# A change to a kernel

A Trainium2 kernel in raw Bass. Each change is traced through the code before it is run; then its result is given, and at the end why.

## The inputs

From the reference program:

~~~python
D_MODEL = 1024
BATCH = 1
SEQ = 512
DEPTH = 1
RET_HEADS = 4
RET_QK_DIM = 128
RET_V_DIM = 256
RET_CHUNK = 128
RET_QK_WIDTH = RET_HEADS * RET_QK_DIM
RET_V_WIDTH = RET_HEADS * RET_V_DIM
ROPE_BASE = 10000.0
SGU_GROUPS = 4
SGU_GROUP_DIM = 256
SGU_CHUNK = 128
SGU_WIDTH = SGU_GROUPS * SGU_GROUP_DIM
IN_WIDTHS = (RET_QK_WIDTH, RET_QK_WIDTH, RET_V_WIDTH, RET_V_WIDTH, SGU_WIDTH, SGU_WIDTH, D_MODEL, D_MODEL)
IN_WIDTH = 7168
IN_SPLITS = (512, 1024, 2048, 3072, 4096, 5120, 6144)
PEER_HEADS = 8
PEER_N_KEYS = 128
PEER_N_EXPERTS = PEER_N_KEYS * PEER_N_KEYS
PEER_KEY_DIM = 256
PEER_HALF = PEER_KEY_DIM // 2
PEER_TOPK = 16
PEER_TOKEN_BLOCK = 128
N_MOD = 6
EPS = 1e-6
_first_inputs = first_inputs
_narrow_inputs = first_inputs
CHUNK = 64
GDN_HEADS = 4
GDN_DK = 128
GDN_DV = 128
CONV_W = 4
GLA_HEADS = 4
GLA_DK = 64
GLA_DV = 128
GLA_RANK = 16
GLA_NORMALIZER = 16.0
HGRN_HEADS = 4
HGRN_EXPAND = 128
HGRN_DV = 128
LB_FLOOR = 1e-30
N_EXPERTS = 16
N_GROUPS = 4
def setup_inputs(seed=0):
    out = dict(first_inputs(seed))
    for name, value in second_inputs(seed + 1).items():
        if name != "x":
            out[name + "_2"] = value
    for name, value in third_inputs(seed + 2).items():
        if name != "x":
            out[name + "_3"] = value
    return out
def setup_inputs(seed=0):
    import zlib
    import numpy as np
    out = dict(_drawn_inputs(seed))
    spreads = {}
    factors = {}
    for name, (base, spread) in spreads.items():
        noise = np.random.default_rng([zlib.crc32(name.encode()), seed]).standard_normal(out[name].shape)
        drawn = base * np.exp(spread * noise) if base else spread * noise
        out[name] = __import__('jax').numpy.asarray(drawn.astype(out[name].dtype))
    for name, factor in factors.items():
        out[name] = (out[name] * factor).astype(out[name].dtype)
    return out
~~~

## The kernel

This version passes the check below. Parts that the changes do not touch are left out, as marked.

~~~python
from collections import namedtuple
from contextlib import ExitStack, contextmanager
from itertools import chain, count
import numpy as np
import concourse.bass as bass
from concourse import mybir
F32 = mybir.dt.float32
U32 = mybir.dt.uint32
F32R = mybir.dt.float32r
ACT = mybir.ActivationFunctionType
ALU = mybir.AluOpType
AX = mybir.AxisListType
# ... lines 13 to 74 left out
    start, core.splits = core.splits, min(end, 2 * len(core.plan))
# ... lines 76 to 80 left out
def split_piece(nc, core, dve, c, half, cols=PIECE):
# ... lines 82 to 127 left out
def project(nc, core, name, xT, runs, kt=KD, loads=(), beside=None, aside=None, after=None, deferred=False):
# ... lines 129 to 319 left out
def project_along(nc, core, name, xT, runs, banks, side, kt=KD):
# ... lines 321 to 436 left out
def copy_transposed(nc, core, act, nf, dst, transposed, copied=None):
# ... lines 438 to 447 left out
def transpose(nc, core, name, src, dst, nf=KD):
# ... lines 449 to 459 left out
def row_stats(nc, core, dve, src, mv, width, groups, first=0):
# ... lines 461 to 474 left out
def inverse_root(nc, core, pool, v, eps, ready, done, number=0):
    pool.wait_ge(ready, number + 1)
    nc.gpsimd.tensor_scalar(v, v, eps, None, ALU.add).then_inc(done, 1)
    pool.wait_ge(done, 2 * number + 1)
    nc.gpsimd.tensor_tensor(v, v, core.minus_half[:, 0:v.shape[1], :], ALU.pow).then_inc(done, 1)
def norm(nc, core, name, src, dst, dstT, eps, rms, gain, shift, rows=()):
    with stage(nc, name, "rows_loaded", "var_ready", "root_ready", "scaled_ready", "centred", "gained", "normed", "transposed", "copied") as (
            block, rows_loaded, var_ready, root_ready, scaled_ready, centred, gained, normed, transposed, copied):
        mv = core.mv[:, 0:NT, :]
        last_done = normed if shift is None else gained
        @block.gpsimd
        def _(pool):
            for step in range(NT + 2):
                if step < NT:
                    inverse_root(nc, core, pool, mv[:, step:step + 1, 1:2], eps, var_ready, root_ready, step)
# ... lines 490 to 538 left out
def closing(nc, core, name, src, yT, how, x, h, eps, rms, gain, shift, loads=(), rows=()):
# ... lines 540 to 546 left out
    mv = core.mv[:, 0:NT, :]
    with stage(nc, name, "loaded", "rows_loaded", "turned", "raised", "lowered", "summed", "var_ready", "root_ready", "cast", "normed", "transposed", "copied") as (
# ... lines 549 to 627 left out
        def _(pool):
            for t in range(NT):
                inverse_root(nc, core, pool, mv[:, t:t + 1, 1:2], eps, var_ready, root_ready, t)
# ... lines 631 to 798 left out
    n, s, H = p.n, p.s, RET_HEADS
# ... lines 800 to 973 left out
        mv = core.mv[:, 24 + i:25 + i, :]
# ... lines 975 to 1008 left out
    n, s, H = p.n, p.s, RET_HEADS
# ... lines 1010 to 1017 left out
            dve.wait_ge(p.rotary_loaded, 32)
        dve.wait_ge(*p.freed(1, i))
        heads, to = heads_of(p.a[:, i, :]), heads_of(core.h[:, t, :])
        cos = p.cosine[:, t, :].unsqueeze(1).to_broadcast([P, 2 * H, 64])
        sin = p.sine[:, t, :].unsqueeze(1).to_broadcast([P, 2 * H, 64])
        a = ra.rearrange("p (h f) -> p h f", f=64)
        b = rb.rearrange("p (h f) -> p h f", f=64)
        nc.vector.tensor_tensor(to[:, :, 0, :], heads[:, :, 0, :], cos, ALU.mult)
        nc.vector.tensor_tensor(to[:, :, 1, :], heads[:, :, 0, :], sin, ALU.mult)
        nc.vector.tensor_tensor(a, heads[:, :, 1, :], sin, ALU.mult)
        nc.vector.tensor_tensor(b, heads[:, :, 1, :], cos, ALU.mult)
        dve.drain()
        nc.vector.tensor_tensor(to[:, :, 0, :], to[:, :, 0, :], a, ALU.subtract)
        nc.vector.tensor_tensor(to[:, :, 1, :], to[:, :, 1, :], b, ALU.add).then_inc(s.rotated, 1)
        dve.drain()
        yield
    dve.wait_ge(s.decay_loaded, 16)
    for h in range(H):
        if h and not p.alone:
            dve.wait_ge(s.summed, h)
        for tile, known in p.score_order:
            dve.wait_ge(s.scored, H if p.alone else len(p.score_order) * h + known)
            nc.vector.scalar_tensor_tensor(p.shares(h, tile, None), p.scores(h, tile), RET_QK_DIM ** -0.5, p.decay(h, tile),
                                           ALU.mult, ALU.mult).then_inc(s.weighted, 1)
        yield
    dve.wait_ge(s.kept_y, H)
    part = lambda g: p.a[:, g // H, (g % H) * RET_DV:(g % H + 1) * RET_DV]
    row_stats(nc, core, dve, part, core.mv[:, 0:n * H, :], RET_DV, n * H)
    dve.drain().then_inc(s.var_ready, 1)
    yield
    dve.wait_ge(s.root_ready, 2)
    for i, t in enumerate(p.tiles):
        for g in range(H * i, H * (i + 1)):
            nc.vector.tensor_scalar(part(g), part(g), core.mv[:, g, 0:1], core.mv[:, g, 1:2], ALU.subtract, ALU.mult)
        dve.drain()
        dve.wait_ge(s.gained, i + 1)
        nc.vector.tensor_tensor(p.a[:, i, :], p.a[:, i, :], core.x[:, t, :], ALU.mult).then_inc(s.normed, 1)
        yield
    for i in range(n):
        dve.wait_ge(*p.freed(11, i))
        row_stats(nc, core, dve, lambda g: p.sv(i), core.mv[:, 16 + i:17 + i, :], D, 1, 12 + 2 * i)
        dve.drain().then_inc(s.var_ready, 1)
        yield
    dve.wait_ge(s.ln_loaded, 32)
    for i in range(n):
        dve.wait_ge(s.root_ready, 2 * (2 + i))
        nc.vector.tensor_scalar(p.sv(i), p.sv(i), core.mv[:, 16 + i, 0:1], core.mv[:, 16 + i, 1:2], ALU.subtract, ALU.mult)
        dve.drain()
        nc.vector.tensor_tensor(p.sv(i), p.sv(i), p.ln_gain, ALU.mult)
        dve.drain()
        nc.vector.tensor_tensor(p.sv(i), p.sv(i), p.ln_shift, ALU.add).then_inc(s.svnormed, 1)
        yield
    dve.wait_ge(p.mixer_b_loaded, 16)
    for i in range(n):
        dve.wait_ge(s.mixed, i + 1)
        dve.wait_ge(*p.freed(13, i))
        for g in range(SGU_GROUPS):
            at = slice(g * SGU_DIM, (g + 1) * SGU_DIM)
            done = nc.vector.scalar_tensor_tensor(p.c[:, i, at], p.mixed_at(i, g), p.mixer_b[:, g:g + 1], p.c[:, i, at], ALU.add, ALU.mult)
        done.then_inc(s.gated, 1)
        yield
    if p.spread_dve is not None:
        yield from p.spread_dve(dve)
    if p.alone:
        return
    for i in range(n):
        lower(CLOSED, i, 0)
        lower(CLOSED, i, 1)
        yield
def mixer_pool_side(nc, core, pool, p):
    n, s, H = p.n, p.s, RET_HEADS
    def mask():
        pool.wait_ge(s.mixer_loaded, 16)
        nc.gpsimd.affine_select(out=p.mixer, in_=p.mixer, compare_op=ALU.is_ge, fill=0.0, base=0,
                                pattern=[[0, SGU_GROUPS], [1, P]], channel_multiplier=-1).then_inc(s.masked, 1)
    if p.alone:
# ... lines 1094 to 1104 stand in the diff
    for i in range(n):
        inverse_root(nc, core, pool, core.mv[:, 16 + i:17 + i, 1:2], 1e-6, s.var_ready, s.root_ready, 1 + i)
        yield
    for i in range(n):
        inverse_root(nc, core, pool, core.mv[:, 24 + i:25 + i, 1:2], 1e-6, s.var_ready, s.root_ready, 1 + n + i)
        yield
WARMING = 4
def first_rows(nc, core, d, mod, c_col, gain, plain_hT, ada_ring, wide, ada_landed, piece_landed):
    ring = over(nc, core.hT_whole, "ada_ring", [P, SLOTS, ADA_LINE])
    rows = mod[:, 0:2, :].rearrange("p a f -> p (a f)")
    mv = core.mv[:, 0:NT, :]
    h = core.h
    chunks = mixer_chunks(d)
    turned = lambda n: plain_hT[:, n // 2, 0, n % 2 * 4:n % 2 * 4 + 4, :]
    with stage(nc, "entry", "zeroed", "c_loaded", "bias_loaded", "gain_loaded", "silu_done", "used", "multiplied", "summed", "shift_ready",
               "rest_loaded", "squared", "root_ready", "centred", "normed", "transposed", "copied", *[f"landed{n}" for n in range(SLOTS)], *[f"x_loaded{t}" for t in range(NT)]) as (
                block, zeroed, c_loaded, bias_loaded, gain_loaded, silu_done, used, multiplied, summed, shift_ready,
                rest_loaded, squared, root_ready, centred, normed, transposed, copied, *loads):
        landed, x_loaded = loads[0:SLOTS], loads[SLOTS:]
        @block.sync
        def _(sp):
            for k in range(KD):
                if 2 <= k < NT + 2:
                    sp.dma_start(core.x[:, k - 2, :], d["x"][0, (k - 2) * P:(k - 1) * P, :]).then_inc(x_loaded[k - 2], 16)
                if k >= SLOTS:
                    sp.wait_ge(used, k - SLOTS + 1)
                sp.dma_start(ring[:, k % SLOTS, :], ada_lines(d, 0, k)).then_inc(landed[k % SLOTS], 16)
            for q in range(WIDE_SLOTS):
                n, half = ALONE_PIECES[q]
                sp.dma_start(wide[q].rearrange("p (k n) -> p k n", k=KD // 2), chunks[n][half]).then_inc(piece_landed[q], 16)
                if q < ADA_SLOTS:
                    sp.dma_start(ada_ring[q], ada_lines(d, *LATER_LINES[q])).then_inc(ada_landed[q], 16)
        @block.gpsimd
        def _(pool):
            nc.gpsimd.memset(mod[:, 0:2, :], 0.0).then_inc(zeroed, 1)
            nc.gpsimd.memset(mod[:, 2:6, :], 0.0).then_inc(zeroed, 1)
            for t in range(NT):
                pool.wait_ge(squared, t + 1)
                nc.gpsimd.tensor_scalar(mv[:, t:t + 1, 1:2], mv[:, t:t + 1, 1:2], 1.0 / D, 1e-6, ALU.mult, ALU.add).then_inc(root_ready, 1)
                pool.wait_ge(root_ready, 2 * t + 1)
                nc.gpsimd.tensor_tensor(mv[:, t:t + 1, 1:2], mv[:, t:t + 1, 1:2], core.minus_half[:, 0:1, :], ALU.pow).then_inc(root_ready, 1)
        @block.scalar
        def _(act):
            act.dma_start(c_col[:], d["c_col"]).then_inc(c_loaded, 16)
            act.wait_ge(zeroed, 1)
            act.dma_start(rows[0:1, :], d["b_ada"][:, 0:ADA_LINE]).then_inc(bias_loaded, 16)
            act.dma_start(gain, d["norm1_g"][0, :].partition_broadcast(P)).then_inc(gain_loaded, 16)
            act.wait_ge(c_loaded, 16)
            nc.scalar.activation(c_col[:], c_col[:], ACT.Silu).then_inc(silu_done, 1)
            act.wait_ge(zeroed, 2)
            act.dma_start(mod[0:1, 2:6, :].rearrange("p a f -> p (a f)"), d["b_ada"][:, ADA_LINE:]).then_inc(rest_loaded, 16)
            for t in range(NT):
                act.wait_ge(root_ready, 2 * t + 2)
                nc.scalar.activation(h[:, t, :], core.x[:, t, :], ACT.Copy, scale=mv[:, t, 1:2]).then_inc(centred, 1)
            for q in range(2):
                act.wait_ge(summed, q + 3)
                nc.scalar.copy(mod[:, 0, q * BANK:(q + 1) * BANK], core.ps[:, q, :]).then_inc(shift_ready, 1)
            for n in range(2 * NT):
                act.wait_ge(transposed, n + 1)
                nc.scalar.copy(turned(n), transposed_view(core, n)).then_inc(copied, 1)
            act.wait_ge(rest_loaded, 16)
        @block.tensor
        def _(pe):
            for t in range(NT):
                pe.wait_ge(x_loaded[t], 16)
                for _ in range(WARMING):
                    nc.tensor.matmul(core.ps[:, 7, :], core.ones[:], core.x[:, t, 0:BANK], start=True, stop=True)
            for n, q in enumerate((2, 3, 0, 1)):
                pe.wait_ge(multiplied, n // 2 + 1)
                nc.tensor.matmul(core.ps[:, q, :], core.ones[:], rows[:, q * BANK:(q + 1) * BANK], start=True, stop=True).then_inc(summed, 1)
            for t in range(NT):
                pe.wait_ge(normed, t + 1)
                transpose_tile(nc, core, t, KD, h, transposed)
        @block.vector
        def _(dve):
            def line(k):
                dve.wait_ge(landed[k % SLOTS], 16 * (k // SLOTS + 1))
                add_lines(nc, dve, rows, ring[:, k % SLOTS, :], c_col[:, k:k + 1]).then_inc(used, 1)
            def measure(t):
                dve.wait_ge(x_loaded[t], 16)
                nc.vector.tensor_tensor_reduce(out=h[:, t, :], in0=core.x[:, t, :], in1=core.x[:, t, :], scale=1.0, scalar=0.0, op0=ALU.mult,
                                               op1=ALU.add, accum_out=mv[:, t, 1:2]).then_inc(squared, 1)
            dve.wait_ge(silu_done, 1)
            dve.wait_ge(bias_loaded, 16)
            for k in range(KD - 1):
                line(k)
                if 2 <= k < NT + 2:
                    measure(k - 2)
            k = KD - 1
            dve.wait_ge(landed[k % SLOTS], 16 * (k // SLOTS + 1))
            for q in (1, 0):
                at = slice(q * D, (q + 1) * D)
                add_lines(nc, dve, rows[:, at], ring[:, k % SLOTS, at], c_col[:, k:k + 1]).then_inc(multiplied, 1)
            dve.wait_ge(gain_loaded, 16)
            for q in range(2):
                dve.wait_ge(summed, q + 1)
                at = slice(q * BANK, (q + 1) * BANK)
                nc.vector.scalar_tensor_tensor(mod[:, 1, at], core.ps[:, 2 + q, :], 1.0, gain[:, at], ALU.add, ALU.mult)
            dve.drain()
            dve.wait_ge(shift_ready, 2)
            for t in range(NT):
                dve.wait_ge(centred, t + 1)
                nc.vector.tensor_tensor(h[:, t, :], h[:, t, :], mod[:, 1, :], ALU.mult)
                dve.drain()
                nc.vector.tensor_tensor(h[:, t, :], h[:, t, :], mod[:, 0, :], ALU.add).then_inc(normed, 1)
PEER_HEADS, PEER_KEYS, TOPK = 8, 128, 16
PICKS = PEER_HEADS * TOPK
PAIRS = 2 * PEER_HEADS
LOWEST = -3.0e38
UNITS = 4
UNIT_HEADS = PEER_HEADS // UNITS
# ... lines 1216 to 1225 stand in the diff
NORM_PICKS = (8, 24, 26, 28, 30, 34, 46)
ROOT_PICKS = (24, 40)
def slot_order():
    order = [(0, 1, 2, 5, 6, 7)[n % 6] for n in range(NARROW_PICKS)] + [3, 4]
    while len(order) < WIDE_PICKS:
        order.append(order[-8])
    last = lambda slot: max(n for n in range(len(order)) if order[n] == slot)
    while len(order) < HEAD_PICKS + 5:
        order.append(min(range(5), key=last))
    order += [8, 5, 6, 9, 7, 10, 11, 12]
    while len(order) < TOTAL_PICKS:
        order.append(order[-SLOTS_UV])
    return order[0:TOTAL_PICKS]
PICK_SIGNALS = ("key_scored", "copied", "read", "shifted", "raised", "routed", "shared", "dotted", "activated", "weighed", "taken", "steps_ready", "x_kept")
class Picks:
    def __init__(self, nc, buffers):
        self.expert, self.sub_s, self.sub_i, self.sub_f, self.top_i, self.digit, self.digit_f, self.key_f, self.steps, self.total, self.gates, self.score, self.weight = buffers
        self.signals = [nc.alloc_semaphore(f"pick_{s}") for s in PICK_SIGNALS]
        (self.key_scored, self.copied, self.read, self.shifted, self.raised, self.routed, self.shared,
         self.dotted, self.activated, self.weighed, self.taken, self.steps_ready, self.x_kept) = self.signals
        self.arrived = [nc.alloc_semaphore(f"pick_arrived{b}") for b in range(SLOTS_UV)]
        self.slot_of = slot_order()
        self.turn_of = turns_before(self.slot_of)
        self.last_of = previous_in(self.slot_of)
        self.issued = 0
    def early_end(self, slot):
        return max(n + 1 for n in range(EARLY_PICKS) if self.slot_of[n] == slot)
    def first_after(self, taken):
        return min(n for n in range(TOTAL_PICKS) if self.last_of[n] is not None and self.last_of[n] >= taken)
def route(nc, dve, k, m, values, spare_keys, sums, spare_sums):
    H, K, Q = UNIT_HEADS, TOPK, UNIT_PICKS
    t, j = divmod(m, UNITS)
    top = k.gates[:, t % 2, H * j:H * (j + 1), :]
    cand = sums.rearrange("p h (i j) -> p h i j", i=K)
    def key_digit(a, op, by):
        nc.vector.tensor_single_scalar(k.digit[:], k.top_i[:].rearrange("p h k -> p (h k)"), by, op)
        dve.drain()
        nc.vector.tensor_copy(k.digit_f[:], k.digit[:])
        yield
        dve.drain()
        hit = cand.rearrange("p h i j -> p (h i) j")
        ids = k.sub_f[:].rearrange("p (h a) k -> p h a k", a=2)
        nc.vector.tensor_tensor(hit, k.steps[:].unsqueeze(1).to_broadcast([P, Q, K]),
                                k.digit_f[:].unsqueeze(2).to_broadcast([P, Q, K]), ALU.is_equal)
        yield
        dve.drain()
        nc.vector.tensor_tensor(cand, cand, ids[:, :, a, :].unsqueeze(2).to_broadcast([P, H, K, K]), ALU.mult)
        yield
        dve.drain()
        nc.vector.tensor_reduce(k.key_f[:, a, :], hit, AX.X, ALU.add)
        yield
        dve.drain()
    dve.wait_ge(k.copied, m + 1)
    for g in range(UNIT_PAIRS + 1):
        if g < UNIT_PAIRS:
            nc.vector.max(k.sub_s[:, g, 0:8], values(g))
        if g:
            nc.vector.max_index(k.sub_i[:, g - 1, 0:8], k.sub_s[:, g - 1, 0:8], values(g - 1))
            nc.vector.match_replace(spare_keys[:, g - 1, :], k.sub_s[:, g - 1, 0:8], values(g - 1), LOWEST)
        yield
        dve.drain()
    for g in range(UNIT_PAIRS + 1):
        if g < UNIT_PAIRS:
            nc.vector.max(k.sub_s[:, g, 8:16], spare_keys[:, g, :])
        if g:
            nc.vector.max_index(k.sub_i[:, g - 1, 8:16], k.sub_s[:, g - 1, 8:16], spare_keys[:, g - 1, :])
        yield
        dve.drain()
    nc.vector.tensor_copy(k.sub_f[:], k.sub_i[:])
    half = k.sub_s[:].rearrange("p (h a) k -> p h a k", a=2)
    nc.vector.tensor_tensor(cand, half[:, :, 0, :].unsqueeze(3).to_broadcast([P, H, K, K]),
                            half[:, :, 1, :].unsqueeze(2).to_broadcast([P, H, K, K]), ALU.add)
    yield
    dve.drain().then_inc(k.read, 1)
    for h in range(H):
        nc.vector.max(top[:, h, 0:8], sums[:, h, :])
    yield
    dve.drain()
    for h in range(H):
        nc.vector.max_index(k.top_i[:, h, 0:8], top[:, h, 0:8], sums[:, h, :])
        nc.vector.match_replace(spare_sums[:, h, :], top[:, h, 0:8], sums[:, h, :], LOWEST)
        yield
    dve.drain()
    for h in range(H):
        nc.vector.max(top[:, h, 8:16], spare_sums[:, h, :])
    yield
    dve.drain()
    for h in range(H):
        nc.vector.max_index(k.top_i[:, h, 8:16], top[:, h, 8:16], spare_sums[:, h, :])
    yield
    dve.drain()
    nc.vector.tensor_tensor(top[:, :, 1:K], top[:, :, 1:K], top[:, :, 0:1].to_broadcast([P, H, K - 1]), ALU.subtract)
    dve.drain()
    nc.vector.memset(top[:, :, 0:1], 0.0).then_inc(k.shifted, 1)
    yield
    yield from key_digit(0, ALU.logical_shift_right, 4)
    yield from key_digit(1, ALU.bitwise_and, K - 1)
    nc.vector.scalar_tensor_tensor(k.expert[:, t, Q * j:Q * (j + 1)], k.key_f[:, 0, :], float(PEER_KEYS), k.key_f[:, 1, :],
                                   ALU.mult, ALU.add).then_inc(k.routed, 1)
    dve.wait_ge(k.raised, m + 1)
    nc.vector.tensor_reduce(k.total[:], top, AX.X, ALU.add)
    dve.drain()
    nc.vector.reciprocal(k.total[:], k.total[:])
    dve.drain()
    nc.vector.tensor_tensor(top, top, k.total[:].unsqueeze(2).to_broadcast([P, H, K]), ALU.mult).then_inc(k.shared, 1)
    yield
    dve.drain()
TO_SHIFTED, ROUTE_STEPS = 17, 26
def raise_scores(nc, act, k, m):
    t, j = divmod(m, UNITS)
    top = k.gates[:, t % 2, UNIT_HEADS * j:UNIT_HEADS * (j + 1), :]
    act.wait_ge(k.shifted, m + 1)
    nc.scalar.activation(top, top, ACT.Exp).then_inc(k.raised, 1)
def start_gather(nc, pool, k, rows, n):
    t, i = divmod(n, PICKS)
    nc.gpsimd.indirect_dma_start(
        out=k.slots[k.slot_of[n]], out_offset=None, in_=rows,
        in_offset=bass.IndirectOffsetOnAxis(ap=k.expert[:, t, i:i + 1], axis=0),
    ).then_inc(k.arrived[k.slot_of[n]], 16)
def dot_pick(nc, core, dve, k, n):
    t, i = divmod(n, PICKS)
    dve.wait_ge(k.arrived[k.slot_of[n]], 16 * (k.turn_of[n] + 1))
    u = k.slots[k.slot_of[n]][:, 0:D]
    nc.vector.tensor_tensor_reduce(out=u, in0=u, in1=core.h[:, t, :], scale=1.0, scalar=0.0, op0=ALU.mult, op1=ALU.add,
                                   accum_out=k.score[:, i:i + 1]).then_inc(k.dotted, 1)
def weigh_picks(nc, act, k, lo, hi):
    if lo == hi:
        return
    act.wait_ge(k.dotted, hi)
    nc.scalar.activation(k.weight[:, lo:hi], k.score[:, lo:hi], ACT.Gelu).then_inc(k.activated, hi - lo)
    act.wait_ge(k.activated, hi)
    act.wait_ge(k.shared, (hi - 1) // UNIT_PICKS + 1)
    for n in range(lo, hi):
        gate = k.gates[:, 0].rearrange("p h k -> p (h k)")[:, n:n + 1]
        nc.scalar.activation(k.weight[:, n:n + 1], k.weight[:, n:n + 1], ACT.Copy, scale=gate).then_inc(k.weighed, 1)
def add_pick(nc, core, dve, k, n):
    v, total, weight = k.slots[k.slot_of[n]][:, D:2 * D], core.x[:, 0, :], k.weight[:, n:n + 1]
    dve.wait_ge(k.weighed, n + 1)
    if n == 0:
        dve.wait_ge(k.x_kept, 16)
        nc.vector.tensor_scalar(total, v, weight, None, ALU.mult).then_inc(k.taken, 1)
    else:
        dve.drain()
        nc.vector.scalar_tensor_tensor(total, v, weight, total, ALU.mult, ALU.add).then_inc(k.taken, 1)
BESIDE_SIGNALS = ("rotary_loaded", "norm2_loaded", "keys_loaded", "mixer_b_loaded", "ada_used", "spread", "cleared", "gain_made", "rows_kept")
ALONE_AT = {"pe": [6, 7, 9, 9, 9, 9, 9, 9, 9, 14, 28, 31, 33, 33, 33, 34, 34, 34, 35, 35, 35, 38],
            "act": [6, 9, 9, 9, 9, 14, 31, 33, 33, 33, 34, 34, 34, 35, 35, 35, 38],
            "dve": [4, 7, 7, 7, 7, 9, 12, 24, 25, 29, 36]}
# ... lines 1374 to 1382 stand in the diff
    return REST_DOTS[q] - sum(REST_TAKEN[q])
def dots_between(q):
    return REST_DOTS[q] - REST_TAKEN[q][1]
def first_mixer(nc, core, d, mod, c_col, a, b, c, k, kept_rows, kept_x, by_tile, plain_hT, wide, landed, ada_ring, ada_landed, mixer_b, rows_uv):
    H = RET_HEADS
    room = core.tmp[:].rearrange("p a n -> p (a n)")
    kept_keys = room[:, 0:512].rearrange("p (h n) -> p h n", h=H)
    lines = LATER_LINES
    halves_of = lambda h: slice(4 * h, 4 * h + 4)
    chunks, queries = mixer_chunks(d), query_chunks(d)
    qT = over(nc, core.x, "alone_queries", [P, PAIRS, P], skip=D)
    keysT = k.slots[1].rearrange("p (g n) -> p g n", g=PAIRS)
    unit_scores = k.slots[3].rearrange("p (g n) -> p g n", g=PAIRS)
    spare_keys = k.slots[4][:, 0:512].rearrange("p (g n) -> p g n", g=UNIT_PAIRS)
    sums = k.slots[4][:, 512:1024].rearrange("p (h n) -> p h n", h=UNIT_HEADS)
    spare_sums = k.slots[4][:, 1024:1536].rearrange("p (h n) -> p h n", h=UNIT_HEADS)
    with stage(nc, "mixer", *[f"alone_{s}" for s in PASS_SIGNALS], *[f"rest_{s}" for s in PASS_SIGNALS], *BESIDE_SIGNALS) as (block, *sems):
        one = Pass(sems[0:len(PASS_SIGNALS)], (0,), ALONE_PIECES)
        two = Pass(sems[len(PASS_SIGNALS):2 * len(PASS_SIGNALS)], (1, 2, 3), REST_PIECES)
        rotary_loaded, norm2_loaded, keys_loaded, mixer_b_loaded, ada_used, spread, cleared, gain_made, rows_kept = sems[2 * len(PASS_SIGNALS):]
        for p in (one, two):
            p.a, p.c, p.values, p.mixer_b = a, c, b, mixer_b
            p.cosine = room[:, 1536:1792].rearrange("p (t f) -> p t f", t=NT)
            p.sine = room[:, 1792:2048].rearrange("p (t f) -> p t f", t=NT)
            p.rotary, p.rotary_loaded = (room[:, 512:1024], room[:, 1024:1536]), rotary_loaded
            p.mixer_b_loaded = mixer_b_loaded
            p.sv = lambda i: b[:, 1 + i, :]
            p.mixed_at = lambda i, g: core.ps[:, 3 + 2 * (i % 2) + g // 2, (g % 2) * SGU_DIM:(g % 2 + 1) * SGU_DIM]
        destination = lambda p, n, i: {0: a[:, i], 1: b[:, p.tiles[i]], 2: core.x[:, p.tiles[i]], 3: c[:, i], 5: b[:, 1 + i], 6: c[:, i], 7: core.x[:, p.tiles[i]]}[n]
        one.evacuated = lambda n, i: destination(one, n // 2, i)
        two.evacuated = lambda n, i: destination(two, n // 2, i)
        source = lambda p, family, i: (core.h[:, p.tiles[i]], a[:, i], c[:, i], a[:, i], core.h[:, p.tiles[i]])[family]
        one.turn_source = lambda family, i: source(one, family, i)
        two.turn_source = lambda family, i: source(two, family, i)
        one.slots, one.turns, one.at, one.before_pe = ALONE_SLOTS, turns_before(ALONE_SLOTS), ALONE_AT, None
        one.landed = [landed[n] for n in ALONE_SLOTS]
        first_yT, first_cT = over(nc, core.h, "alone_yT", [P, KD, P]), over(nc, c, "alone_cT", [P, KD, P])
        sources = {**{n: plain_hT[:, 0, 0] for n in range(16)}, 8: first_yT, 9: first_yT, 16: first_yT, 17: first_yT, 18: first_cT, 19: first_cT}
        one.x_of = lambda n, i, kk: sources[n][:, kk, :]
        one.weights = lambda q, k2: wide[ALONE_SLOTS[q]][:, k2 * BANK:(k2 + 1) * BANK]
        one.score_order = ((0, 1),)
        one.queries, one.keys = (lambda h, tile: first_cT[:, h, :]), (lambda h, tile: first_cT[:, H + h, :])
        one.scores = lambda h, tile: core.ps[:, 5, h * P:(h + 1) * P]
        one.shares = lambda h, tile, t: room[:, 512 + h * P:512 + (h + 1) * P]
        first_decay = over(nc, core.h, "alone_decay", [P, H, P], skip=D)
        one.decay = lambda h, tile: first_decay[:, h, :]
        one.retained = lambda h, i: core.ps[:, 3 + h // 2, (h % 2) * RET_DV:(h % 2 + 1) * RET_DV]
        one.kept_parts = lambda h: [(a[:, 0, h * RET_DV:(h + 1) * RET_DV], one.retained(h, 0))]
        one.kept_keys = kept_keys
        one.turned_high = lambda family, i, half: (first_cT, first_yT, first_yT, first_cT, plain_hT[:, 0, 1])[family][:, halves_of(half), :]
        one.mixer = over(nc, core.h, "alone_mixer", [P, SGU_GROUPS, P], skip=2 * D)[:]
        one.ln_gain, one.ln_shift = core.x[:, 3, :], core.h[:, 3, :]
        one.gate, one.shift, one.gain = mod[:, 2, :], mod[:, 3, :], mod[:, 4, :]
        one.products = (room[:, 512:1024], room[:, 1024:1536])
        two.at, two.spread_pe, two.spread_act, two.spread_dve = REST_AT, None, None, None
        two.slots = [q % 3 for q in range(2 * MIX_CHUNKS)]
        two.turns, two.landed = turns_before(two.slots), [landed[8 + slot] for slot in two.slots]
        tokens = (NT - 1) * P
        yT, mT, qkT = over(nc, core.h, "rest_yT", [P, KD, tokens], skip=D), over(nc, c, "rest_mT", [P, KD, tokens]), over(nc, c, "rest_qkT", [P, KD, tokens])
        at_tile = lambda buf, half, i: buf[:, halves_of(half), i * P:(i + 1) * P]
        def rest_x(n, i, kk):
            if n in (8, 9, 16, 17):
                return yT[:, kk, i * P:(i + 1) * P]
            if n in (18, 19):
                return mT[:, kk, i * P:(i + 1) * P]
            return plain_hT[:, 1 + i, 0, kk, :]
        two.x_of = rest_x
        two.ring = (wide[4], wide[5], wide[0])
        two.weights = lambda q, k2: two.ring[q % 3][:, k2 * BANK:(k2 + 1) * BANK]
        two.score_order = ((1, 1), (2, 2), (0, 4), (3, 4))
        past = lambda tile: max(tile, 1) - 1
        two.queries = lambda h, tile: qkT[:, h, past(tile) * P:]
        two.keys = lambda h, tile: qkT[:, H + h, past(tile) * P:(past(tile) + 1) * P] if tile else kept_keys[:, h, :]
        two.scores = lambda h, tile: (core.ps[:, 5, 0:384], core.ps[:, 6, 0:384], core.ps[:, 7, 0:256], core.ps[:, 5, 384:512])[tile]
        all_shares = room[:, 512:2048].rearrange("p (s n) -> p s n", s=NT)
        two.shares = lambda h, tile, t: all_shares[:, tile, 0:tokens - past(tile) * P] if t is None else all_shares[:, tile, (past(t) - past(tile)) * P:(past(t) - past(tile) + 1) * P]
# ... lines 1459 to 1628 left out
        def _(dve):
# ... lines 1630 to 1662 left out
            take(range(dots_before(2 * MIX_CHUNKS - 1), EARLY_PICKS), ())
# ... lines 1664 to 1668 left out
        def _(pool):
# ... lines 1670 to 1686 left out
            k.issued = k.first_after(EARLY_PICKS)
# ... lines 1688 to 1706 left out
    mv = core.mv[:, t, :]
# ... lines 1708 to 1760 left out
def peer(nc, core, d, mod, k, by_tile, wide, kept_rows, kept_x):
    H, K, Q = UNIT_HEADS, TOPK, UNIT_PICKS
# ... lines 1763 to 1767 left out
    with buffers(nc, qT=[P, PAIRS, tokens], keysT=[P, PAIRS, PEER_KEYS], scores_even=[P, PAIRS, PEER_KEYS]) as (qT, keysT, scores_even):
        with stage(nc, "peer", "keys_loaded", "evacuated", "projected", "cast", "weighted", "used_slot", "summed", "added", "rows_loaded", "second_loaded", "squared", "var_ready",
# ... lines 1770 to 1791 left out
            def _(pool):
                def gather(n):
# ... lines 1794 to 1796 left out
                    if slot > 4 and (before is None or before < EARLY_PICKS):
# ... lines 1798 to 1803 left out
                    elif before < HEAD_PICKS:
                        pool.wait_ge(k.taken, before + 1)
                    else:
                        pool.wait_ge(used_slot, before - HEAD_PICKS + 1)
# ... lines 1808 to 1817 left out
            def _(pe):
# ... lines 1819 to 1851 left out
                for t in range(NT):
# ... lines 1853 to 1858 left out
                    for i in range(0 if t else HEAD_PICKS, PICKS):
                        n = t * PICKS + i
                        pe.wait_ge(weighted, n - HEAD_PICKS + 1)
                        for q in range(2):
                            mm = nc.tensor.matmul(banks(t)[q], diagonal[:, n % DIAGONALS, :],
                                                  k.slots[k.slot_of[n]][:, D + q * BANK:D + (q + 1) * BANK], start=i == (0 if t else HEAD_PICKS), stop=i == PICKS - 1)
# ... lines 1865 to 1867 left out
            def _(dve):
                values_of = lambda m: lambda g: key_scores(m // UNITS)[:, UNIT_PAIRS * (m % UNITS) + g, :]
                router_of = lambda m: route(nc, dve, k, m, values_of(m), spare_keys, sums, spare_sums)
                def weigh(n):
                    t, i = divmod(n, PICKS)
                    dve.wait_ge(k.activated, n + 1)
                    if n >= HEAD_PICKS + DIAGONALS:
                        dve.wait_ge(used_slot, n - HEAD_PICKS - DIAGONALS + 1)
# ... lines 1876 to 1913 left out
                        nc.vector.scalar_tensor_tensor(h_rows, h_rows, mv[:, 1:2], shift, ALU.mult, ALU.add)
                split_first(nc, core, dve, start, first)
                routers = {m: router_of(m) for m in range(UNITS, NT * UNITS)}
                def head_adds(q):
                    for n in range(HEAD_DOTS[q - 1] if q else EARLY_PICKS, HEAD_DOTS[q]):
                        add_pick(nc, core, dve, k, n)
                for q, upto in enumerate(HEAD_DOTS):
                    if q < 6:
                        low_piece(nc, core, dve, first + 1 + q // 2, q % 2, cast, q + 1)
                    if q:
                        head_adds(q - 1)
                    for n in range(HEAD_DOTS[q - 1] if q else EARLY_PICKS, upto):
                        dot_pick(nc, core, dve, k, n)
                    advance(routers[UNITS], HEAD_ROUTE[q])
                head_adds(2 * UNITS - 1)
                for _ in routers[UNITS]:
                    pass
                for n in range(HEAD_PICKS, TOTAL_PICKS):
                    t, i = divmod(n, PICKS)
                    m = n // Q + LEAD
                    router = routers[m] if m < NT * UNITS else iter(())
                    dot_pick(nc, core, dve, k, n)
                    if n > HEAD_PICKS:
                        weigh(n - 1)
                    advance(router, 1 if t else 2)
                    if n % Q == Q - 1:
                        for _ in router:
                            pass
                    if t and i == 4:
                        add_experts(t - 1)
                    elif t and i in NORM_PICKS:
                        norm_step(t - 1, NORM_PICKS.index(i))
                weigh(TOTAL_PICKS - 1)
                add_experts(NT - 1)
            @block.scalar
            def _(act):
                def copy_scores(m, bank):
                    t, j = divmod(m, UNITS)
                    if t == 2:
                        act.wait_ge(projected, 1)
                    if t == 3:
                        act.wait_ge(k.read, m - 2 * UNITS + 1)
                    act.wait_ge(k.key_scored, m + 1)
                    nc.scalar.copy(key_scores(t)[:, UNIT_PAIRS * j:UNIT_PAIRS * (j + 1), :],
                                   core.ps[:, bank, :].rearrange("p (g n) -> p g n", g=UNIT_PAIRS)).then_inc(k.copied, 1)
                def activate(n):
                    i = n % PICKS
                    act.wait_ge(k.dotted, n + 1)
                    nc.scalar.activation(k.weight[:, i:i + 1], k.score[:, i:i + 1], ACT.Gelu).then_inc(k.activated, 1)
                def head_picks(q):
                    lo = HEAD_DOTS[q - 1] if q else EARLY_PICKS
                    weigh_picks(nc, act, k, lo, HEAD_DOTS[q])
                cast_piece(nc, core, act, first + 1, 0).then_inc(cast, 1)
                for j in range(UNITS):
                    head_picks(2 * j)
                    for f in range(4):
                        act.wait_ge(core.products, QUARTERS * (first + j) + f + 1)
                        nc.scalar.copy(qT[:, 4 * j + f, :], core.ps[:, f, 0:tokens]).then_inc(evacuated, 1)
                    if j < UNITS - 1:
                        cast_piece(nc, core, act, first + j + 1, 1).then_inc(cast, 1)
                    if j < UNITS - 2:
                        cast_piece(nc, core, act, first + j + 2, 0).then_inc(cast, 1)
                    if j:
                        copy_scores(UNITS + j - 1, 6 + (j - 1) % 2)
                    head_picks(2 * j + 1)
                copy_scores(2 * UNITS - 1, 7)
                raise_scores(nc, act, k, UNITS)
                for n in range(HEAD_PICKS, TOTAL_PICKS):
                    t, i = divmod(n, PICKS)
                    activate(n)
                    if n % Q == (RAISE_PICK if t else FIRST_RAISE) and UNITS < n // Q + LEAD < NT * UNITS:
                        raise_scores(nc, act, k, n // Q + LEAD)
                    if i == 2 and 1 <= t < NT - 1:
                        for j in range(UNITS):
                            copy_scores(UNITS * (t + 1) + j, j)
        leave(nc, core, first_g, gain, shift)
# ... lines 1990 to 1996 stand in the diff
                 key_f=[P, 2, UNIT_PICKS], steps=[P, TOPK], total=[P, UNIT_HEADS], gates=[P, 2, PEER_HEADS, TOPK], score=[P, PICKS], weight=[P, PICKS]) as (
            mod, c_col, fifth, mixer_b, *small):
        k = Picks(nc, small)
        in_mod, in_features = over(nc, mod, "slots_mod", [P, 3, 2 * D]), over(nc, core.hT_whole, "slots_first", [P, 2 * D])
        k.slots = [in_mod[:, 0], fifth[:], in_features[:], in_mod[:, 1], in_mod[:, 2]]
        by_tile = over(nc, core.hT_whole, "h_by_tile", [P, NT, 2, KD, P], F32R)
        plain_hT = over(nc, core.hT_whole, "h_plain", [P, NT, 2, KD, P])
        landed = [nc.alloc_semaphore(f"block_landed{n}") for n in range(11)]
        ada_landed = [nc.alloc_semaphore(f"ada_landed{n}") for n in range(ADA_SLOTS)]
        kept_rows = nc.dram_tensor("kept_rows", (1, 4, D), F32, kind="Internal").ap()
        kept_x = nc.dram_tensor("kept_x", (P, D), F32, kind="Internal").ap()
        with buffers(nc, a=[P, NT - 1, D], b=[P, NT, D], c=[P, NT - 1, D]) as (a, b, c):
            spare_a, spare_b, spare_c = a[:, 1:3, :], b[:, 2:4, :], c[:, 1:3, :]
            ada_ring = [spare.rearrange("p a n -> p (a n)") for spare in (spare_a, spare_c, spare_b)]
            wide = [over(nc, buf, "wide", [P, 2, PIECE])[:, half, :] for buf in (core.raw, core.high, core.low) for half in range(2)] + ada_ring[0:2]
            k.slots += [wide[1], wide[2], wide[3]]
            first_rows(nc, core, d, mod, c_col, core.row_a[:], plain_hT, ada_ring, wide, ada_landed, landed)
            first_mixer(nc, core, d, mod, c_col, a, b, c, k, kept_rows, kept_x, by_tile, plain_hT, wide, landed, ada_ring, ada_landed, mixer_b, d["peer_uv"])
        peer(nc, core, d, mod, k, by_tile, wide, kept_rows, kept_x)
        RETIRED.extend(k.signals + k.arrived + landed + ada_landed)
def plan_one(d):
    return [("peer_q", cut) for cut in query_chunks(d)]
STRIP = [0, 512, 896, 1152]
PACKED = 1280
def strip(buf, s, lo=0, hi=None):
    return buf[:, STRIP[s] + lo:STRIP[s] + (SEQ - s * P if hi is None else hi)]
def soft_maximum(nc, name, parts):
    with stage(nc, name, "shifted", "logged") as (block, shifted, logged):
        @block.vector
        def _(dve):
            for x, _, sign, bias, _, _ in parts:
                nc.vector.tensor_scalar(x, x, sign, bias, ALU.mult, ALU.add).then_inc(shifted, 1)
            for n, (x, tmp, _, _, a, _) in enumerate(parts):
                dve.wait_ge(logged, n + 1)
                nc.vector.scalar_tensor_tensor(x, x, a, tmp, ALU.max, ALU.add)
        @block.scalar
        def _(act):
            for n, (x, tmp, _, _, _, minus_a) in enumerate(parts):
                act.wait_ge(shifted, n + 1)
                nc.scalar.activation(tmp, x, ACT.Abs, bias=minus_a)
            act.drain()
            for x, tmp, *_ in parts:
                nc.scalar.activation(tmp, tmp, ACT.Exp, scale=-1.0)
            act.drain()
            for x, tmp, *_ in parts:
                nc.scalar.activation(tmp, tmp, ACT.Ln, bias=1.0).then_inc(logged, 1)
def load_rows(nc, name, loads, zeroed=()):
    with stage(nc, name, "loaded") as (block, loaded):
        @block.sync
        def _(sp):
            for dst, src in loads:
                sp.dma_start(dst, src).then_inc(loaded, 16)
            sp.wait_ge(loaded, 16 * len(loads))
        if zeroed:
            @block.gpsimd
            def _(pool):
                for z in zeroed:
                    nc.gpsimd.memset(z, 0.0)
def row_columns(nc, core, name, rows, cols, h):
    with stage(nc, name, "turned") as (block, turned):
        @block.tensor
        def _(pe):
            for n, row in enumerate(rows):
                for t in range(NT):
                    mm = nc.tensor.transpose(core.ps[:, n, t * h:(t + 1) * h], row[:, t * P:(t + 1) * P], core.ident[0:h, 0:h])
                mm.then_inc(turned, 1)
        @block.vector
        def _(dve):
            for n in range(len(rows)):
                dve.wait_ge(turned, n + 1)
                nc.vector.tensor_copy(cols[:, n, :, :].rearrange("p h t -> p t h"),
                                      core.ps[:, n, 0:NT * h].rearrange("p (t h) -> p t h", t=NT))
def gated_heads(nc, core, y, gate, gain, width, before=None):
    f = y.shape[2]
    heads = f // width
    n = NT * heads
    mv = core.mv[:, 0:n, :]
    def pool_part(pool, var_ready, root_ready):
        inverse_root(nc, core, pool, mv[:, :, 1:2], 1e-6, var_ready, root_ready)
# ... lines 2076 to 2112 left out
    H, N = GDN_HEADS, 2 * GDN_HEADS
# ... lines 2114 to 2448 left out
    H = GDN_HEADS
# ... lines 2450 to 2471 left out
def channel_decay(nc, core, name, units, v, o, masks, runs, tables, sums=None):
    H = len(units[0][0])
# ... lines 2474 to 2743 left out
    H = 4
# ... lines 2745 to 2788 left out
    H = 4
# ... lines 2790 to 2836 left out
def branch_features(nc, core, o, gate, gain, share, oT, squash_share, tables, loads, ahead, bound=None):
    heads = GDN_HEADS
    mv = core.mv[:, 0:NT * heads, :]
# ... lines 2840 to 2872 left out
    def pool_part(pool, loaded, squashed, var_ready, root_ready, normed, turned, copied, come, *more):
        inverse_root(nc, core, pool, mv[:, :, 1:2], 1e-6, var_ready, root_ready)
# ... lines 2875 to 3018 left out
    with buffers(nc, before=[P, P], resets=[P, NT, EXPERTS], order=[P, NT, EXPERTS], number=[P, EXPERTS], whole=([P, EXPERTS], U32),
                 tiles=[P, EXPERTS], base=[P, EXPERTS], place_f=[P, NT, EXPERTS], mine=[P, NT, EXPERTS], part=[P, NT, EXPERTS],
                 row_f=[P, NT, 2], slot_steps=[P, ROW_TILES], piece_steps=[P, PIECES], reached=[P, ROW_TILES, EXPERTS],
                 owner=[P, ROW_TILES]) as (
            before, resets, order, number, whole, tiles, base, place_f, mine, part, row_f, slot_steps, piece_steps, reached, owner), \
# ... lines 3024 to 3444 left out
def gated_features(nc, core, y, gate, func, gain, width, yT, before, measured, tables, loads):
    heads = D // width
    mv = core.mv[:, 0:NT * heads, :]
# ... lines 3448 to 3460 left out
    def pool_part(pool, loaded, squashed, var_ready, root_ready, normed, turned, copied, cleared):
        for q in range(2):
            inverse_root(nc, core, pool, mv[:, 2 * heads * q:2 * heads * (q + 1), 1:2], 1e-6, var_ready, root_ready, q)
# ... lines 3464 to 3573 left out
    H = M_HEADS
# ... lines 3575 to 3613 left out
    H, tiles = S_HEADS, 2 * KD
# ... lines 3615 to 3665 left out
def conv_ffn(nc, core, d, out):
# ... lines 3667 to 3677 left out
    mv = core.mv[:, 0:NT, :]
    with buffers(nc, taps=[P, 2, 3, FF_TILES], conv_bias=[P, 2, FF_TILES], hidden=[P, FF_TILES, SEQ], gate=[P, 2, 2, SEQ], low=([P, 8, SEQ], F32R)) as (
# ... lines 3680 to 3686 left out
        with stage(nc, "ffn", "loaded", "rows_loaded", "free0", "free1", "convolved", "activated", "hidden_split", "var_ready", "root_ready", "normed", "stored") as (
# ... lines 3688 to 3829 left out
            def _(pool):
                for t in range(NT):
                    inverse_root(nc, core, pool, mv[:, t:t + 1, 1:2], 1e-5, var_ready, root_ready, t)
# ... lines 3833 to 3866 left out
    core = Core()
    core.plan, core.loaded, core.taken, core.splits = plan_one(d) + plan_two(d) + plan_three(d), 0, 0, 0
    with ExitStack() as ctx:
        sb = lambda n, s, dt=F32: place(nc, ctx, n, s, dt)
        core.x = sb("x_tokens", [P, NT, D])
        core.h = sb("h_tokens", [P, NT, D])
        core.hT_whole = sb("h_features", [P, 2, KD, SEQ], F32R)
        core.hT = two_parts(core.hT_whole)
        core.raw = sb("ring_raw", [P, 2, PIECE])
        core.high = sb("ring_high", [P, 2, PIECE], F32R)
        core.low = sb("ring_low", [P, 2, PIECE], F32R)
        core.ident = sb("ident", [P, P])
        core.ones = sb("ones", [P, P])
        core.row_a = sb("row_a", [P, D])
        core.row_b = sb("row_b", [P, D])
        core.tmp = sb("evacuation_tmp", [P, NT, BANK])
        core.bn = sb("bn_parts", [P, 32, 6])
        core.mv = sb("mean_var", [P, 32, 2])
        core.minus_half = sb("minus_half", [P, 32, 1])
        core.ps = ctx.enter_context(nc.psum_tensor("psum", [P, 8, BANK], F32))
        sem = lambda n: ctx.enter_context(nc.semaphore(n))
        core.landed = [sem(f"piece_landed{h}") for h in range(2)]
        core.split = [sem(f"piece_split{h}") for h in range(2)]
        core.used = sem("half_used")
        core.products = sem("products")
# ... lines 3892 to 3901 left out
        core.causal = sb("causal", [P, P])
        core.one_row = sb("one_row", [16, SEQ])
        core.tile_row = sb("tile_row", [P, SEQ])
        core.moe_entries = nc.dram_tensor("moe_entries", (ROW_TILES * P, D), F32, kind="Internal").ap()
        core.moe_results = nc.dram_tensor("moe_results", (ROW_TILES * P, D), F32, kind="Internal").ap()
        core.entries_cleared = sem("entries_cleared")
        core.top_rows = nc.dram_tensor("top_rows", (M_HEADS, SEQ), F32, kind="Internal").ap()
        core.sum_rows = nc.dram_tensor("sum_rows", (S_HEADS, SEQ), F32, kind="Internal").ap()
        core.unit_rows = nc.dram_tensor("unit_rows", (2 * GDN_HEADS, SEQ), F32, kind="Internal").ap()
        core.gate_rows = nc.dram_tensor("gate_rows", (GDN_HEADS, SEQ), F32, kind="Internal").ap()
        core.kept_h = nc.dram_tensor("kept_h", (P, NT, D), F32, kind="Internal").ap()
        core.stash = {name: nc.dram_tensor(f"stash_{name}", (P, NT, BANK), F32, kind="Internal").ap() for name in STASHED}
        core.stage_rows = over(nc, core.row_a, "stage_rows", [P, NT, BANK])
# ... lines 3915 to 3986 left out
~~~

## The check

Each version is built for the chip and then run in the instruction-level simulator with its race detector on. The run must end, and the outputs must be finite and agree with the reference within bounds. A version can fail by a data race, a semaphore race, a deadlock, NaN or inf, wrong values, a read of memory that it has not written, or a refusal by the build. The simulator fills memory that was never written with NaN and refuses most reads of bytes that still belong to an earlier tile. The race detector takes semaphore waits and drains, with what follows from them, as order. Queue order serves between TensorE's matmuls and transposes, except in the row-tile case below; on another engine it does not order a compute instruction's write after an earlier compute instruction's read, whatever the distance. It also counts as data races, when nothing orders them, two engines on one PSUM bank and 32-partition quadrant, reads included; two matmuls from different row tiles of one tiling mode into one bank and quadrant; and two Pool instructions in which different Q7 cores both read or both write the same 16 partitions, the cores being counted from each operand's start partition. A wait on an engine's compute instruction covers its earlier compute instructions. Most reads of SBUF or PSUM bytes last written under another tensor's name are refused, padding included.

## Change 1, to the kernel above

~~~diff
--- before.py
+++ after.py
@@ -1094,11 +1094,11 @@
         mask()
         pool.wait_ge(s.gn_loaded, 16)
     for i, t in enumerate(p.tiles):
-        if i == 1 or n == 1:
-            inverse_root(nc, core, pool, core.mv[:, 0:n * H, 1:2], 1e-6, s.var_ready, s.root_ready, 0)
         pool.wait_ge(*p.freed(5, i))
         nc.gpsimd.tensor_tensor(core.x[:, t, :], core.x[:, t, :], core.row_a[:], ALU.mult).then_inc(s.gained, 1)
         yield
+    inverse_root(nc, core, pool, core.mv[:, 0:n * H, 1:2], 1e-6, s.var_ready, s.root_ready, 0)
+    yield
     if not p.alone:
         mask()
         yield
@@ -1216,10 +1216,10 @@
 UNIT_PAIRS = 2 * UNIT_HEADS
 UNIT_PICKS = PICKS // UNITS
 TOTAL_PICKS = NT * PICKS
-EARLY_PICKS = 98
-HEAD_PICKS = 114
+EARLY_PICKS = 95
+HEAD_PICKS = 111
 NARROW_PICKS = 44
-WIDE_PICKS = 91
+WIDE_PICKS = 86
 SLOTS_UV = 13
 DIAGONALS = 4
 LEAD = 2
@@ -1374,9 +1374,9 @@
 REST_AT = {"pe": [1, 16, 18, 20, 21, 26, 26, 29, 29, 32, 32, 35, 42, 44, 46, 77, 80, 86, 89, 91, 93, 104, 105, 106, 108, 109, 110],
            "act": [5, 6, 6, 9, 10, 11, 12, 14, 14, 15, 30, 30, 31, 35, 35, 35, 36, 36, 36],
            "dve": [4, 4, 5, 8, 9, 10, 11, 12, 13, 13, 14, 23, 24, 24, 24, 25, 26, 28, 28, 29],
-           "pool": [12, 12, 13, 18, 24, 24, 25]}
+           "pool": [12, 12, 12, 13, 18, 24, 24, 25]}
 REST_ROUTE = [7, 15, 23, 26, 26, 28, 35, 42, 47, 52, 57, 62, 62, 62, 65, 69, 76, 78]
-REST_TAKEN = [(0, 0)] * 2 + [(0, 1)] + [(1, 1), (1, 2)] * 5 + [(1, 2), (2, 1)] * 5 + [(1, 1), (1, 1), (1, 2), (1, 1), (1, 1), (1, 2), (1, 1)] + [(1, 2), (2, 1)] * 4 + [(1, 1), (0, 0)]
+REST_TAKEN = [(0, 0)] * 2 + [(0, 1)] + [(1, 1), (1, 2)] * 5 + [(1, 2), (2, 1)] * 5 + [(1, 1), (1, 1), (1, 2), (1, 1), (1, 1), (1, 2), (1, 1)] + [(1, 2), (2, 1)] * 3 + [(1, 1), (1, 1), (1, 0), (0, 0)]
 REST_DOTS = [sum(sum(taken) for taken in REST_TAKEN[0:q + 1]) for q in range(2 * MIX_CHUNKS)]
 REST_RAISE = {3: 1, 8: 2, 15: 3}
 def dots_before(q):
@@ -1990,7 +1990,7 @@
 HEAD_TAKEN = (2, 2, 2, 2, 2, 2, 2, 2)
 HEAD_DOTS = [EARLY_PICKS + sum(HEAD_TAKEN[0:q + 1]) for q in range(2 * UNITS)]
 HEAD_ROUTE = (0, 0, 0, 0, 4, 4, 4, 6)
-RAISE_PICK, FIRST_RAISE = 24, 26
+RAISE_PICK, FIRST_RAISE = 24, 24
 def block_one(nc, core, d):
     with buffers(nc, mod=[P, 6, D], c_col=[P, KD], fifth=[P, 2 * D], mixer_b=[P, SGU_GROUPS], expert=([P, NT, PICKS], U32), sub_s=[P, UNIT_PAIRS, TOPK],
                  sub_i=([P, UNIT_PAIRS, TOPK], U32), sub_f=[P, UNIT_PAIRS, TOPK], top_i=([P, UNIT_HEADS, TOPK], U32), digit=([P, UNIT_PICKS], U32), digit_f=[P, UNIT_PICKS],
~~~

### Trace

1. The hunks, in order.
 - `mixer_pool_side`: `inverse_root(..., 0)` on `core.mv[:, 0:n * H, 1:2]` moves from inside the gain loop to after it, with one more `yield`. Touches `var_ready`, `root_ready`, `gained`, `core.x`, `core.mv`.
 - `EARLY_PICKS` 98 to 95, `HEAD_PICKS` 114 to 111, `WIDE_PICKS` 91 to 86. Touches slot order, gathers, `taken`, `dotted`, `used_slot`, the PE start flag.
 - `REST_AT["pool"]` gains one entry, `12`.
 - The tail of `REST_TAKEN` changes.
 - `FIRST_RAISE` 26 to 24: the pick after which ACT raises unit 5.

2. The moved root, in semaphore values. `inverse_root` with number 0 waits `ready` at 1, increments `done`, waits `done` at 1, increments again. The later calls use numbers `1 + i` and `1 + n + i` and still follow it, so `root_ready` counts in the same order. DVE waits `s.root_ready, 2` for the head statistics and `2 * (2 + i)` for the gate statistics, and number 1+i ends at 2*(1+i)+2, the same figure. Between the two Pool instructions the wait on `done` remains. The gain product touches `core.x` and `core.row_a`; the root touches `core.mv` and `core.minus_half`. The Trainium skill's GPSIMD page says that consecutive Pool instructions are no barrier between cores, but these share no written bytes, and both start at partition 0, so each core keeps its own 16 partitions.

3. Can the alone pass (n = 1) now hang? Order was root, then `freed(5, 0)`, then gain. It is now `freed(5, 0)`, gain, root. By `destination(one, n // 2, i)`, chunk 5 goes to `core.x`, the output gate. DVE takes `root_ready` 2 first and `gained` 1 second, so it needs both and issues neither wait between Pool's two. The root needs `var_ready` 1, which DVE gives after `kept_y` without reading `gained`. One cycle would be chunk 5's evacuation depending on `normed`; chunks 8, 9, 16 and 17 read `first_yT`, while `sources` gives the plain features for chunk 5. No cycle appears.

4. The rest pass (n = 3). Pool's yields are now 3 gains, 1 root, 1 mask, 3 and 3 roots: 11, formerly 10. The list has 8 entries, formerly 7, so three steps remain past the list in both. The mapping becomes gain 12, 12, 12; root 13; mask 18; roots 24, 24, 25. Only the third gain (13 to 12) and the root (12 to 13) move.

5. Does the root at 13 come too late for DVE? DVE's list reads: 3 rotary steps at 4, 4, 5; 4 heads at 8 to 11; statistics at 12; norms at 13, 13, 14. DVE therefore waits `root_ready` 2 at its 13 while Pool makes it at its 13. If Pool's gathers at 13 came first and needed DVE's picks of 13, there would be a cycle. A like pairing exists elsewhere: statistics at 23, 24, 24 and the first gate norm at 24 wait on the root that Pool makes at 24. That is consistent with same-step pairing, but it is not proof; the loop that consumes the lists is left out. The third gain at 12 needs `freed(5, 2)`; the second, at 12 before too, already needs `freed(5, 1)` of that chunk. The lines that evacuate are left out. The printed lines give no cycle.

6. `REST_TAKEN`: length 2+1+10+10+7+6+4 = 40, as the old 2+1+10+10+7+8+2. Sums: 0+1+25+30+16 = 72 over the first 30; then 18, then 2+2+1+0, giving 95 = `EARLY_PICKS`. The old tail gave 72+24+2 = 98. From entry 36 the running sums are 92, 94, 95, 95 against 93, 96, 98, 98, so no pick is needed sooner than before. `take(range(dots_before(39), EARLY_PICKS), ())` is range(95, 95), empty as range(98, 98) was. The new pair `(1, 0)` leaves an empty second part; `weigh_picks` returns on `lo == hi`, and `(0, 0)` already had empty parts on both sides.

7. `slot_order` by hand. Picks 0 to 43 run over 0, 1, 2, 5, 6, 7; 44 and 45 are slots 3 and 4. From 38 the period of eight is 2, 5, 6, 7, 0, 1, 3, 4. It ends at 85, where (85-38) % 8 = 7, slot 4. Last uses: 2 at 78, 5 at 79, 6 at 80, 7 at 81, 0 at 82, 1 at 83, 3 at 84, 4 at 85. Then the least recently used of 0 to 4 gives 2, 0, 1, 3, 4 from 86 through 115 (`HEAD_PICKS + 5` = 116), six full turns. Then 116 is slot 8, 117 slot 5, 118 slot 6, 119 slot 9, 120 slot 7, and 121 to 123 are slots 10 to 12. From 124 the period is 13, and 111 to 123 holds each slot once.

8. Gathers at the stage boundary. `first_after(95)` is the first n whose predecessor is at least 95; from 91 on `last_of[n]` = n-5, so n = 100, five beyond as the old 103 was. Picks 95 to 99 use slots 4, 2, 0, 1, 3, never the weight buffers. In `peer`, n = 100 to 115 have `before` 95 to 110, below 111, and wait `taken` 96 to 111; the head adds reach exactly 111. Pick 116 in slot 8 has no predecessor; 117, 118 and 120 have 79, 80, 81, all below 95, so the `slot > 4` branch covers them. Pick 124 follows 111 in slot 2 and waits `used_slot` 1. Slots 8 to 12 never occur before the tail. `early_end` for slots 5, 6, 7 is 80, 81, 82, computed from the new order.

9. Head counts. `HEAD_DOTS` ends at 95+16 = 111 = `HEAD_PICKS`, so dot and add ranges meet the tail loop. PE starts its sum at `i == HEAD_PICKS` = 111 and loops from the same value; `weighted` and the diagonal reuse subtract the same constant. `weigh_picks` at hi = 111 waits `shared` 110//32+1 = 4, unit 3, as before.

10. Does `FIRST_RAISE` 24 make ACT and DVE wait on each other? Tail n = 111 starts router 5 (3+2) at two steps a pick. Counting `route`: 5+5+1+1+2+1+1+1 = 17 steps to `shifted`, 8 for the digits, 1 to the end: 26. After n = 119 there have been 18 steps, so `shifted` reaches 6 there. ACT at n = 120 (120 % 32 = 24) waits `dotted` 121, then `shifted` 6. DVE's weigh(119) at n = 120 needs `activated` 120, given earlier. DVE waits `raised` 6 in step 26, at n = 123, after dot 120. With the old 26, n = 122 fitted a start at 114 likewise. Value 24 is still hit once within 111 to 127.

11. Unit 4 is drained before the tail, so pick 128 has its experts. Unit 5 finishes at 123, before pick 160. `copied` 6 comes from ACT's j = 2, ahead of the tail.

12. Weighing: every count follows the constants and no fault is found. The riskiest access is DVE's head norm reading the root that Pool now writes after all gains; `dve.wait_ge(s.root_ready, 2)` closes it for data. What is left is a hang through the left-out scheduling loop, which no printed line supports. The forecast is a pass.

Verdict before the run: it passes the check (chance of passing: 90 in 100).

### Result

The version passed the check. It also gave the right result on a Trainium2 chip.

## Why change 1 passed

A near version failed with a data race:

~~~text
RaceCondition: Single-core race (core 0)
READ(weight_16) without proper synchronization with prior op WRITE(weight_16) which is Activation instruction #319, but this READ is only synchronized with Activation instructions through #317.
Prior Instruction I-10779 : ACT Activation out=[dt.float32@weight_16_set+93:[[128, 128], [1, 2]]] in=[dt.float32@score_15_set+93:[[128, 128], [1, 2]], 0, 1, 0] func=ActivationFunctionType.Gelu  update:S[pick_activated]+=2
[cut]
~~~

From that version to this one:

~~~diff
--- before.py
+++ after.py
@@ -1217,6 +1217,6 @@
 UNIT_PICKS = PICKS // UNITS
 TOTAL_PICKS = NT * PICKS
-EARLY_PICKS = 93
-HEAD_PICKS = 109
+EARLY_PICKS = 95
+HEAD_PICKS = 111
 NARROW_PICKS = 44
 WIDE_PICKS = 86
~~~

The change's early total lives in two places: the `EARLY_PICKS` constant and the `REST_TAKEN` table. The table's entries sum to 72 + 18 + 5 = 95, and `EARLY_PICKS = 95` agrees, so the mixer finishes picks 0 to 94 and the head starts at 95.

The near version kept this table but had `EARLY_PICKS = 93` and `HEAD_PICKS = 109`. Its `HEAD_DOTS[0]` is 93 + 2 = 95, so the head's first `weigh_picks` covers `lo, hi` = 93, 95. That is the write in the message: Gelu at offset 93, two elements, `pick_activated` += 2. Picks 93 and 94 had, by the table, already raised `activated` to 95. `act.wait_ge(k.activated, hi)` asks for 95 and is met before the second Gelu. The message names only the writer; the reader is likely the following ACT `Copy` of `k.weight[:, n:n + 1]`, whose wait on `activated` is met by the older increments.

The rule is the check's: on ACT, queue order does not replace a wait or drain. The repeat would also dot slots that `out=u` had overwritten, and add both picks twice (not run past the race). With 95, the head's first group is 95 to 96 and waits for 97, which its own Gelu completes.

The trace in hindsight. The forecast was right. Step 6 decided it: it summed the table to 95 and set it equal to `EARLY_PICKS`. Step 9 carried the same boundary on to 95 + 16 = 111. Neither step followed what a mismatch would do to `activated`, and step 12 named another access as the riskiest, while the near run shows the count itself to be the tight place.

Recounted: 40 entries, slots 86 to 123, `first_after(95)` = 100, and 17 and 26 route steps all hold. One clause of step 5 is false: the statistics at 23, 24, 24 do not wait on that root but feed it through `var_ready`; only the gate norm waits on it. 

Step 5 rested on a left-out scheduling loop and left a possible hang open. The pass settles that in the simulator, and the separate chip result was right too.

To carry over. When a change moves a pick boundary held both as a constant and as the sum of a schedule table, add up the table and compare; if the constant is smaller, picks are repeated and cumulative waits such as `activated` are met by the first round's increments.
